# A change to a kernel

A Trainium2 kernel in Tile. Each change is traced through the code before it is run; then its result is given, and at the end why.

## The inputs

From the reference program:

~~~python
D_MODEL = 1024
BATCH = 1
SEQ = 1024
DEPTH = 1
GRID_W = 64
MEM_LEN = 256
ML_HEADS = 4
ML_WIDTH = D_MODEL // 2
ML_DIM = ML_WIDTH // ML_HEADS
ML_CHUNK = 128
NA_HEADS = 8
NA_WIDTH = D_MODEL - ML_WIDTH
NA_DIM = NA_WIDTH // NA_HEADS
NA_ROWS = 8
NA_COLS = 16
XA_HEADS = 4
XA_DIM = D_MODEL // XA_HEADS
D_FF = 128 * ((8 * D_MODEL // 3 + 127) // 128)
IN_COLS = 4 * ML_WIDTH + 4 * ML_HEADS + 3 * NA_WIDTH
DN_ALPHA = (2.0 * DEPTH) ** 0.25
DN_BETA = (8.0 * DEPTH) ** -0.25
LN_EPS = 1e-5
kernel_name = "hybrid_mlstm_natten_encoder"
_drawn_inputs = setup_inputs
def setup_inputs(seed: int = 0) -> dict:
    key = jax.random.key(seed)
    ks = jax.random.split(key, 28)
    L = DEPTH
    nrm = lambda k, shape: jax.random.normal(k, shape, jnp.float32)
    fb = jnp.linspace(3.0, 6.0, ML_HEADS, dtype=jnp.float32)
    f_fwd = 4 * ML_WIDTH + ML_HEADS
    f_bwd = 4 * ML_WIDTH + 3 * ML_HEADS
    b_in = 0.02 * nrm(ks[5], (L, IN_COLS))
    b_in = b_in.at[:, f_fwd:f_fwd + ML_HEADS].add(fb).at[:, f_bwd:f_bwd + ML_HEADS].add(fb)
    return {
        'x': nrm(ks[0], (BATCH, SEQ, D_MODEL)),
        'mem': nrm(ks[1], (BATCH, MEM_LEN, D_MODEL)),
        'ln_in_w': 1.0 + 0.02 * nrm(ks[2], (D_MODEL,)),
        'ln_in_b': 0.02 * nrm(ks[3], (D_MODEL,)),
        'w_in': nrm(ks[4], (L, D_MODEL, IN_COLS)) * D_MODEL ** -0.5,
        'b_in': b_in,
        'ml_norm_w': 1.0 + 0.02 * nrm(ks[6], (L, ML_WIDTH)),
        'na_rpb': 0.02 * nrm(ks[7], (L, NA_HEADS, 2 * NA_ROWS - 1, 2 * NA_COLS - 1)),
        'w_mix_out': nrm(ks[8], (L, D_MODEL, D_MODEL)) * (D_MODEL ** -0.5 * DN_BETA),
        'b_mix_out': 0.02 * nrm(ks[9], (L, D_MODEL)),
        'ln1_w': 1.0 + 0.02 * nrm(ks[10], (L, D_MODEL)),
        'ln1_b': 0.02 * nrm(ks[11], (L, D_MODEL)),
        'w_xq': nrm(ks[12], (L, D_MODEL, D_MODEL)) * D_MODEL ** -0.5,
        'w_xkv': nrm(ks[13], (L, D_MODEL, 2 * D_MODEL)) * D_MODEL ** -0.5,
        'w_xo': nrm(ks[14], (L, D_MODEL, D_MODEL)) * (D_MODEL ** -0.5 * DN_BETA),
        'b_xo': 0.02 * nrm(ks[15], (L, D_MODEL)),
        'ln2_w': 1.0 + 0.02 * nrm(ks[16], (L, D_MODEL)),
        'ln2_b': 0.02 * nrm(ks[17], (L, D_MODEL)),
        'w_up': nrm(ks[18], (L, D_MODEL, 2 * D_FF)) * D_MODEL ** -0.5,
        'b_up': 0.02 * nrm(ks[19], (L, 2 * D_FF)),
        'w_dw': nrm(ks[20], (L, 3, 2 * D_FF)) * 3.0 ** -0.5,
        'b_dw': 0.02 * nrm(ks[21], (L, 2 * D_FF)),
        'w_down': nrm(ks[22], (L, D_FF, D_MODEL)) * (D_FF ** -0.5 * DN_BETA),
        'b_down': 0.02 * nrm(ks[23], (L, D_MODEL)),
        'ln3_w': 1.0 + 0.02 * nrm(ks[24], (L, D_MODEL)),
        'ln3_b': 0.02 * nrm(ks[25], (L, D_MODEL)),
    }
def setup_inputs(seed=0):
    import zlib
    import numpy as np
    out = dict(_drawn_inputs(seed))
    spreads = {}
    factors = {'ml_norm_w': 21.518,
     'na_rpb': 171.859,
     'b_mix_out': 11.62,
     'ln1_w': 2.793,
     'ln1_b': 2.737,
     'b_xo': 3.286,
     'ln2_w': 2.724,
     'ln2_b': 2.698,
     'b_up': 6.462,
     'b_dw': 6.243,
     'b_down': 13.011,
     'ln3_w': 23.203,
     'ln3_b': 22.851}
    for name, (base, spread) in spreads.items():
        noise = np.random.default_rng([zlib.crc32(name.encode()), seed]).standard_normal(out[name].shape)
        drawn = base * np.exp(spread * noise) if base else spread * noise
        out[name] = jnp.asarray(drawn.astype(out[name].dtype))
    for name, factor in factors.items():
        out[name] = (out[name] * factor).astype(out[name].dtype)
    return out
~~~

## The kernel

This version passes the check below. Parts that the changes do not touch are left out, as marked.

~~~python
from contextlib import ExitStack, nullcontext
from functools import partial
import concourse.bass as bass
import concourse.tile as tile
from concourse import mybir
from concourse._compat import with_exitstack
F32 = mybir.dt.float32
F32R = mybir.dt.float32r
BF = mybir.dt.bfloat16
F16 = mybir.dt.float16
I32 = mybir.dt.int32
AF = mybir.ActivationFunctionType
OP = mybir.AluOpType
PSUM = bass.MemoryType.PSUM
D = 1024
SEQ = 1024
MEM = 256
NT = 8
FF = 2816
NFF = FF // 128
ALPHA = 2.0 ** 0.25
EPS = 1e-5
WP = 1088
BIG = 1e30
def mix(tc, anchor, main, total, fill, ftotal, lag, start=None):
    done = fdone = 0.0
    anchor[0] = start
    names = []
    more = True
    for cost in main:
        done += cost
        names.append(anchor[0])
        at = names[-1 - lag] if len(names) > lag else None
        while more and fdone / ftotal < done / total and at is not None:
            with tc.issue_after(at.ins):
                c = next(fill, None)
            if c is None:
                more = False
            else:
                fdone += c
    run(fill)
def run(gen):
    for _ in gen:
        pass
@with_exitstack
def encoder(ctx, tc, I, out):
    nc = tc.nc
    V, A, G, T, S = nc.vector, nc.scalar, nc.gpsimd, nc.tensor, nc.sync
    anchor = [None]
# ... lines 50 to 52 left out
    vecs = ctx.enter_context(tc.tile_pool(name="vecs", bufs=1, reuse_waits="tile"))
    wp = ctx.enter_context(tc.tile_pool(name="weights", bufs=1, reuse_waits="tile"))
    xp = ctx.enter_context(tc.tile_pool(name="acts", bufs=1, reuse_waits="tile"))
# ... lines 56 to 58 left out
    SET = dict(tk="XXYYYZ", cl="X", xk="X", xv="X", st="X", stb="Y", s="Y", mem="XXYYYZ", cu="XXYYYZ", G="Z", num="Y", o="X", S="Y", xq="X", pv="X", S2="XXYYYZ",
               fill="ZX", out="XXYYYZ", z="XXYYYZ", mx=["tp"], my="Y", dx=["tp", "tp", "X", "X"], zw="YYYZ", dn=["tp", "tp", "X", "X", "Y", "Y", "Y", "Z"])
# ... lines 61 to 84 left out
    G.affine_select(ident, ident, pattern=[[-1, 128]], compare_op=OP.not_equal, fill=1.0, base=0,
# ... lines 86 to 94 left out
    def wload(src, a, b, eng=None, raw=None):
        n = a * b
        if raw is None:
# ... lines 98 to 101 left out
        S.dma_start(r3, src)
        A.activation(hi[:, :n], r3, AF.Copy)
        (eng or G).tensor_tensor(lo[:, :n], r3, hi[:, :n].bitcast(F32), OP.subtract)
        return (hi[:, :n].rearrange("p (a b) -> p a b", a=a), lo[:, :n].rearrange("p (a b) -> p a b", a=a))
    def wload16(src, a, b, s, pool=False, raw=None):
        if raw is None:
            raw = wp.tile([128, WP], F32, name="wraw", tag="wraw", bufs=2)[:, :a * b]
        hi, lo = (wp.tile([128, a * b], F16, name=t, tag=t, bufs=5) for t in ("whi", "wlo"))
        S.dma_start(raw, src)
        if pool:
            A.activation(hi, raw, AF.Copy, scale=s)
            G.tensor_scalar(raw, raw, s, None, op0=OP.mult)
            G.tensor_tensor(lo, raw, hi, OP.subtract)
# ... lines 115 to 139 left out
        V.tensor_scalar(p.bitcast(I32), b.bitcast(I32), 0x7F800000, None, op0=OP.bitwise_and)
# ... lines 141 to 145 left out
        V.tensor_reduce(b, pb, axis=mybir.AxisListType.X, op=OP.max)
    def scale_of(cols, e, name="mx"):
        am = col()
        V.tensor_reduce(am, cols, axis=mybir.AxisListType.X, op=OP.max)
# ... lines 150 to 159 left out
    def split16(hi, lo, src, s):
        A.activation(hi, src, AF.Copy, scale=s)
        return V.scalar_tensor_tensor(lo, src, s, hi, op0=OP.mult, op1=OP.subtract)
    def survey_gen(pool, src, tag):
        for ap, i in src:
# ... lines 165 to 178 left out
    def split(hi, lo, src):
        A.activation(hi, src, AF.Copy)
        V.tensor_tensor(lo, src, hi.bitcast(F32), OP.subtract)
    eased = [None]
    def ln_tile(r, w_t, b_t, small, late=False, hold=None, eps=EPS, parts=1, pieces=2):
        st = small.tile([128, pieces, 6], F32, name="lnst", tag=f"lnst{pieces}", bufs=3 if pieces == 2 else 1)
        with (tc.issue_after(hold.ins) if hold is not None else nullcontext()):
# ... lines 186 to 192 left out
        if late and w_t is None:
            return V.tensor_scalar(r, r, mv[:, 0:1], rs[:, 0:1], op0=OP.subtract, op1=OP.mult)
        if late:
            for i in range(parts):
                c = slice(i * D // parts, (i + 1) * D // parts)
                V.scalar_tensor_tensor(r[:, c], r[:, c], mv[:, 0:1], w_t[:, c], op0=OP.subtract, op1=OP.mult)
# ... lines 199 to 201 left out
        A.activation(r, r, AF.Identity, scale=rs[:, 0:1], bias=rs[:, 1:2])
        if w_t is None:
# ... lines 204 to 207 left out
    def to_T(h, dst, tt):
        dh, dl = dst[tt // 4]
# ... lines 210 to 215 left out
    def to_T16(h, dst, tt, s):
        hi, lo = dst[tt // 4]
# ... lines 218 to 223 left out
    with ExitStack() as ca:
        yml = None
        with ExitStack() as cm:
# ... lines 227 to 229 left out
            gates = ml.tile([128, NT, 16], F32, name="gates")
# ... lines 231 to 253 left out
            def chunk_gen(src, n, out, raw=None):
                if raw is None:
                    raw = [wp.tile([128, WP], F32, name="wraw", tag="wraw", bufs=2)[:, :4 * n] for i in range(2)]
                for i in range(2):
                    S.dma_start(raw[i], src[i])
# ... lines 259 to 270 left out
                out.append(([tuple(t_.rearrange("p (k c) -> p k c", k=4) for t_ in (h[i], l[i])) for i in range(2)], c))
# ... lines 272 to 275 left out
            for t_, cm_, st_ in ((triU, -1, 1), (triL, 1, -1)):
                G.memset(t_, 1.0)
                G.affine_select(t_, t_, pattern=[[st_, 128]], compare_op=OP.is_ge, fill=0.0, base=0,
# ... lines 279 to 282 left out
            def gate_gen():
# ... lines 284 to 295 left out
                V.tensor_tensor(lf, lf, tmp, OP.subtract)
# ... lines 297 to 304 left out
                for d in range(2):
                    V.tensor_tensor(dv(g_sb, d), iv[d], dv(a_sb, d), OP.subtract)
# ... lines 307 to 348 left out
                A.activation(ir, Mr, AF.Exp, scale=-1.0, bias=mcol)
# ... lines 350 to 355 left out
                V.tensor_tensor(ekw, g_sb, u_sb, OP.subtract)
                A.activation(ekw, ekw, AF.Exp)
                V.tensor_tensor(dec, pb[:, 0:64], u_sb, OP.subtract)
# ... lines 359 to 367 left out
            def cu_prep(u, home=None):
# ... lines 369 to 383 left out
                if home is not None:
                    t_ = home()
# ... lines 386 to 391 left out
                G.tensor_tensor(S3, A11, A21, OP.subtract)
                G.tensor_tensor(S2, S1, A11, OP.subtract)
                G.tensor_tensor(S4, A12, S2, OP.subtract)
# ... lines 395 to 397 left out
                for i, src in enumerate((S1, S2, S3, S4)):
                    split16(sh_[:, i * 512:i * 512 + 512], sl[:, i * 512:i * 512 + 512], src, s)
# ... lines 400 to 407 left out
            def cu_take(u, ps, row, a, add):
                f = 2 * (u % 2) + row
                i = f + (4 if u < 2 else 0)
                for hf in range(2):
                    dst = qk[hf][1 if u < 2 else 0][:, f].rearrange("p (j a t) -> p a j t", a=2, t=128)[:, a]
                    src = ps.rearrange("p (j t) -> p j t", t=128)[:, 2 * hf:2 * hf + 2]
                    if add:
                        V.scalar_tensor_tensor(dst, src, cu[u][1], dst, op0=OP.mult, op1=OP.add)
                    else:
                        A.activation(dst, src, AF.Identity, scale=cu[u][1], bias=bsc[:, i:i + 1])
            def units_gen(first):
# ... lines 419 to 421 left out
                for u in range(4):
                    next(nxt, None)
                    X, Z, W = bank("cu"), bank("cu"), bank("cu")
# ... lines 425 to 451 left out
            with ExitStack() as c2:
# ... lines 453 to 462 left out
                with ExitStack() as c1:
# ... lines 464 to 467 left out
                    def load_x(tt):
                        if tt < NT:
# ... lines 470 to 474 left out
                    def split_w(n):
                        if n < 16 and n not in got:
                            hi, lo = (wp.tile([128, 1024], F32R, name=t_, tag=t_, bufs=5) for t_ in ("whi", "wlo"))
                            A.activation(hi, wr4[:, n % 4], AF.Copy)
                            (G if n % 2 else V).tensor_tensor(lo, wr4[:, n % 4], hi.bitcast(F32), OP.subtract)
# ... lines 480 to 495 left out
                    def norm_a(tt):
                        if tt < NT:
                            ln_tile(xs[tt], lnw, lnb, smallA)
                            S.dma_start(h0_d[tt * 128:(tt + 1) * 128, :], xs[tt])
                    def norm_b(tt):
                        if tt >= NT:
# ... lines 502 to 510 left out
                    def rows(items):
                        o = 0
                        for dst, name, n in items:
# ... lines 514 to 517 left out
                        for dst, name, n in items:
                            for a in range(0, n, 512):
# ... lines 520 to 522 left out
                                (V.tensor_copy if a else partial(A.activation, func=AF.Copy))(dst[:, a:a + m], ps)
# ... lines 524 to 612 left out
                def tsum_gen(pool):
                    for k in range(4):
                        for hf in range(2):
# ... lines 616 to 618 left out
                            G.tensor_tensor(T1, g("B12", 0), g("B11", 0), OP.subtract)
                            G.tensor_tensor(T1, T1, g("B12", 1), OP.add)
                            G.tensor_tensor(T1, T1, g("B11", 1), OP.subtract)
                            G.tensor_tensor(T3, g("B22", 0), g("B12", 0), OP.subtract)
                            G.tensor_tensor(T3, T3, g("B22", 1), OP.add)
                            G.tensor_tensor(T3, T3, g("B12", 1), OP.subtract)
                            G.tensor_tensor(T2, g("B22", 0), T1, OP.subtract)
                            G.tensor_tensor(T2, T2, g("B22", 1), OP.add)
                            G.tensor_tensor(T4, g("B21", 0), T2, OP.subtract)
                            G.tensor_tensor(T4, T4, g("B21", 1), OP.add)
                            yield
                            for n, src in (("T1", T1), ("T2", T2), ("T3", T3), ("T4", T4)):
                                A.activation(g(n, 0), src, AF.Copy)
                                V.tensor_tensor(g(n, 1), src, g(n, 0), OP.subtract)
# ... lines 633 to 680 left out
                with ExitStack() as c1:
# ... lines 682 to 691 left out
                    for c in range(4):
                        w, ic = cw[2 + c]
                        for tt in range(NT):
# ... lines 695 to 721 left out
                            if tt % 2:
                                with tc.issue_after(d.ins):
# ... lines 724 to 728 left out
            mw = cm.enter_context(tc.tile_pool(name="mw", bufs=1, reuse_waits="tile"))
# ... lines 730 to 745 left out
            def state(c, d, kw, prev, new, name):
                for hp in range(2):
                    ps = bank(name)[:, :258].rearrange("p (h e) -> p h e", h=2)
                    for i in range(2):
                        anchor[0] = T.matmul(ps[:, i, :], kw[:, 2 * hp + i, :], Vc(c)[:, 2 * hp + i, :], start=True,
                                             stop=True)
                    for i in range(2):
                        h = 2 * hp + i
                        k = d * 32 + c * 4 + h
                        if prev is None:
# ... lines 756 to 763 left out
            def back_gen():
                for i in range(3):
                    cbt.append(vecs.tile([128, D], F32, name=f"vec{i}", tag=f"vec{i}"))
                cbt.append(mw.tile([128, 903], F32, name="cb3"))
# ... lines 768 to 773 left out
            def prep(c):
# ... lines 775 to 779 left out
                for d in range(2):
# ... lines 781 to 783 left out
                    for h in range(4):
                        A.activation(E[:, h, :], E[:, h, :], AF.Exp, scale=-1.0,
                                     bias=g_sb[:, k0 + h:k0 + h + 1])
                    s_ = 1 - 2 * d
                    G.affine_select(E, E, pattern=[[0, 4], [s_, 128]], compare_op=OP.is_ge, fill=0.0,
                                    base=0, channel_multiplier=-s_)
                    Es.append(E)
# ... lines 791 to 795 left out
                    Qs.append(q2)
# ... lines 797 to 805 left out
            wc, cb = {}, {}
            def col_load(n):
                if n < 8:
# ... lines 809 to 811 left out
                    cb[n] = raw, h, l, bound_of([raw], [h.bitcast(BF)])
            def col_split(n):
                if n < 8:
                    raw, h, l, l1 = cb.pop(n)
# ... lines 816 to 818 left out
            def col_gen(todo):
# ... lines 820 to 822 left out
                for i, a in todo:
# ... lines 824 to 830 left out
                    V.tensor_scalar(e, ps, c, bsc[:, 8 + i:9 + i], op0=OP.mult, op1=OP.add)
                    if a == 0:
                        col_split(n + 1)
                    else:
                        col_load(n + 2)
                    S.dma_start(nqk_d[i].rearrange("p (j a t) -> p a j t", a=2, t=128)[:, a],
                                e.rearrange("p (j t) -> p j t", t=128))
                    yield 1
            bg = back_gen()
            for n, _ in enumerate(units_gen(cu0)):
                if n >= 14:
                    next(bg, None)
            run(bg)
            prep(0)
            gram(0)
            yml = tuple(t.rearrange("p (k t) -> p k t", k=4) for t in slot("X1"))
            def ml_gen():
                Cf = None
                kw = k_weighted(0, 0)
                for c in range(NT):
                    cs = slice(c * 128, (c + 1) * 128)
                    mo, Es, Qs = pre.pop(c)
                    if c < 7:
                        prep(c + 1)
                    yield 0
                    hm = mw.tile([128, 4, 128], F32, name="hm", tag="hm", bufs=2)
                    for d in range(2):
                        k0 = d * 32 + c * 4
                        Cs = Cf if d == 0 else partial(Cb, c)
                        for hp in range(2):
                            ps = bank("num")[:, :258].rearrange("p (h e) -> p h e", h=2)
                            for i in range(2):
                                h = 2 * hp + i
                                T.matmul(ps[:, i, :], Es[d][:, h, :], Vc(c)[:, h, :], start=True, stop=Qs[d] is None)
                                if Qs[d] is not None:
                                    anchor[0] = T.matmul(ps[:, i, :], Qs[d][:, h, :], Cs(h), start=False,
                                                         stop=True)
                            dn = mw.tile([128, 2], F32, name="dn", bufs=4)
                            V.scalar_tensor_tensor(dn, ps[:, :, 128], -1.0, dmin[:, k0 + 2 * hp:k0 + 2 * hp + 2],
                                                   op0=OP.mult, op1=OP.max)
                            V.tensor_tensor(dn, ps[:, :, 128], dn, OP.max)
                            V.reciprocal(dn, dn)
                            for i in range(2):
                                h = 2 * hp + i
                                if d == 0:
                                    A.activation(hm[:, h, :], ps[:, i, :128], AF.Copy, scale=dn[:, i:i + 1])
                                else:
                                    V.scalar_tensor_tensor(hm[:, h, :], ps[:, i, :128], dn[:, i:i + 1], hm[:, h, :],
                                                           op0=OP.mult, op1=OP.add)
                        yield 1.8
                    if c < 7:
                        Ct = mw.tile([128, 4, 129], F32, name="Cf", tag="Cf", bufs=2)
                        Cn = partial(lambda t_, h: t_[:, h, :], Ct)
                        state(c, 0, kw, Cf, Cn, "st")
                        Cf = Cn
                        gram(c + 1)
                        kw = k_weighted(c + 1, 0) if c < 6 else None
                    yield 2.3
                    st = mw.tile([128, 4, 6], F32, name="hst", bufs=2)
                    mv = mw.tile([128, 4, 2], F32, name="hmv", bufs=2)
                    for h in range(4):
                        V.bn_stats(st[:, h, :], hm[:, h, :])
                    for h in range(4):
                        V.bn_aggr(mv[:, h, :], st[:, h, :])
                    rs = mw.tile([128, 4], F32, name="hrs", bufs=2)
                    V.tensor_scalar(rs, mv[:, :, 1], EPS, None, op0=OP.add)
                    G.tensor_tensor(rs, rs, mhalf, OP.pow)
                    nb = mw.tile([128, 4], F32, name="hnb", bufs=2)
                    V.scalar_tensor_tensor(nb, mv[:, :, 0], -1.0, rs, op0=OP.mult, op1=OP.mult)
                    for h in range(4):
                        A.activation(hm[:, h, :], hm[:, h, :], AF.Identity, scale=rs[:, h:h + 1], bias=nb[:, h:h + 1])
                    V.tensor_tensor(hm, hm, mo.rearrange("p (h t) -> p h t", h=4), OP.mult)
                    pt = tbank()
                    for h in range(4):
                        T.transpose(pt[:, h, :], hm[:, h, :], ident)
                    split(yml[0][:, :, cs], yml[1][:, :, cs], pt)
                    yield 0.5
            cg = col_gen([(i, a) for i in corder for a in range(2)])
            next(cg)
            mix(tc, anchor, ml_gen(), 48.3, cg, 12, 3)
# ... lines 911 to 917 stand in the diff
                    rs[tt] = wp.tile([128, WP], F32, name="wraw", tag="wraw", bufs=2)[:, :D]
                elif home is not None:
                    rs[tt] = home(tt)
                else:
                    rs[tt] = work.tile([128, D], F32, name="r", tag="r", bufs=rbufs)
                S.dma_start(rs[tt], res[tt * 128:(tt + 1) * 128, :])
            load_r(todo[0])
            if late:
                load_r(todo[1])
            yield 0
            done, begun = [], {}
            def part(ps, tt, ch, ks):
                for k in ks:
                    yh, yl = y(k, tt)
                    wh, wl = w[k]
                    cc = slice(ch * 512, ch * 512 + 512)
                    mm3(ps, yh, yl, wh[:, 0, cc], wl[:, 0, cc], k == 0, k == 3)
            for tt in todo[:lead]:
                for ch in range(2):
                    begun[tt, ch] = bank(name)
                    part(begun[tt, ch], tt, ch, range(3))
            for n, tt in enumerate(todo):
                if n + 1 < NT and not late:
                    load_r(todo[n + 1])
                r = rs.pop(tt)
                for ch in range(2):
                    if (tt, ch) in begun:
                        ps = begun[tt, ch]
                        part(ps, tt, ch, (3,))
                    else:
                        ps = bank(name)
                        part(ps, tt, ch, range(4))
                    rc = r[:, ch * 512:ch * 512 + 512]
                    if bias is not None:
                        V.scalar_tensor_tensor(rc, rc, alpha, ps, op0=OP.mult, op1=OP.add)
                    else:
                        V.tensor_tensor(rc, ps, rc, OP.add)
                    if done and ch == 0:
                        S.dma_start(*done.pop())
# ... lines 957 to 962 stand in the diff
                    done.append((dst[tt * 128:(tt + 1) * 128, :], r))
                    if not late or n == NT - 1:
                        S.dma_start(*done.pop())
                if after is not None:
                    yield from after(tt, r)
        wA = out_w("w_mix_out", 0, (None, V, None, V))
        yna = tuple(t.rearrange("p (k t) -> p k t", k=4) for t in slot("X2"))
        with ExitStack() as cn:
            nw = cn.enter_context(tc.tile_pool(name="nw", bufs=1, reuse_waits="tile"))
            masks = vecs.tile([128, D], F32, name="vec0", tag="vec0").bitcast(BF)[:, :1920]
            G.dma_start(masks, I["na_mask"])
            mo_ = {}
            o = 0
            for ct in range(3):
                for R in (8, 12):
                    mo_[ct, R] = masks[:, o:o + R * 32].rearrange("p (r c) -> p r c", c=32)
                    o += R * 32
            tabs = {}
            def tab_tiles(ct):
                for rt, R in ((0, 8), (1, 12), (3, 8)):
                    tabs[ct, rt] = nw.tile([128, R, 32], F32, name=f"tb{ct}_{rt}")
            def q_tiles(i):
                return tuple(nw.tile([128, 4, 128], F32R, name=f"qs{n}{i}") for n in "hl")
            tab_tiles(0)
            qs = [q_tiles(0)]
            tab_tiles(1)
            wide1 = nw.tile([128, 12, 48], F32, name="wide")
            tab_tiles(2)
            qs += [q_tiles(1), q_tiles(2)]
            for n_, w_, b_ in (("qr", 1024, 2), ("kr", 1024, 2), ("kh", 1024, 2), ("r", 1024, 2)):
                nw.tile([128, w_], F32, name=n_, tag=n_, bufs=b_)
            for (a_, b_), e_ in zip(qs, (V, G, G)):
                e_.memset(a_.bitcast(F32), 0.0)
                e_.memset(b_.bitcast(F32), 0.0)
            CB = [0, 8, 24, 32]
            vload = [None]
            GSLOT = (0, 1, 4, 7)
            BG = ((0, 0, 2), (2, 0, 3), (5, 1, 4), (8, 2, 4))
            def pv_gen(p, cb, vt, PT):
                po = bank("o").rearrange("p (g t) -> p g t", g=4)
                for b in range(4):
                    s0, g0, g1 = BG[b]
                    for h in range(2):
                        hs = slice(h * 64, h * 64 + 64)
                        anchor[0] = T.matmul(po[hs, g0:g1, hs], vt[:, b, hs], PT[:, s0:s0 + g1 - g0, hs], start=b == 0,
                                             stop=b == 3, skip_group_check=True)
                    yield 1
                for h in range(2):
                    hs = slice(h * 64, h * 64 + 64)
                    src = po[hs, :, hs].rearrange("p g (r c) -> p g r c", c=16)
                    oh, ol = (y[hs, p, :].rearrange("p (g r c) -> p g r c", r=4, c=64)
                              [:, :, :, cb * 16:cb * 16 + 16] for y in yna)
                    split(oh, ol, src)
            def na_gen():
                late = None
                n = 0
                for p in range(4):
                    if p % 2:
                        wide = wide1
                    else:
                        wide = vecs.tile([128, D], F32, name="vec1", tag="vec1")[:, :576].rearrange(
                            "p (r c) -> p r c", r=12)
                    S.dma_start(wide, I["na_wide"][p])
                    if p == 0:
                        qr = vecs.tile([128, D], F32, name="vec2", tag="vec2").rearrange("p (r c) -> p r c", c=64)
                        kr = wp.tile([128, WP], F32, name="wraw", tag="wraw", bufs=2)[:, :D].rearrange(
                            "p (r c) -> p r c", c=64)
                    else:
                        qr = nw.tile([128, 16, 64], F32, name="qr", tag="qr", bufs=2)
                        kr = nw.tile([128, 16, 64], F32, name="kr", tag="kr", bufs=2)
                    S.dma_start(qr, nqk_d[p].rearrange("p (r c) -> p r c", c=64))
                    S.dma_start(kr, nqk_d[4 + p].rearrange("p (r c) -> p r c", c=64))
                    for cb in range(4):
                        ct = (0, 1, 1, 2)[cb]
                        k0 = CB[cb]
                        if cb != 2:
                            for rt, R, dk0 in ((0, 8, 4), (1, 12, 0), (3, 8, 0)):
                                tb = tabs[ct, rt]
                                x0 = (16, 8, 0)[ct]
                                G.tensor_tensor(tb, mo_[ct, R], wide[:, dk0:dk0 + R, x0:x0 + 32], OP.subtract)
                        qh, ql = qs[n % 3]
                        n += 1
                        for h in range(2):
                            hs = slice(h * 64, h * 64 + 64)
                            src = qr[hs, :, cb * 16:cb * 16 + 16].rearrange("p (g r) c -> p g r c", r=4)
# ... lines 1048 to 1054 stand in the diff
                            for c in (slice(0, 32), slice(32, 64)):
                                A.activation(kh[:, :, c], kr[:, :, c], AF.Copy)
                                (G if p else V).tensor_tensor(kl[:, :, c], kr[:, :, c], kh[:, :, c].bitcast(F32),
                                                              OP.subtract)
                        vt = nw.tile([128, 4, 128], F32, name="vt", tag="vt", bufs=3)
                        for g in range(4):
                            vload[0] = S.dma_start(vt[:, g, :],
                                        bass.AP(tensor=nv_d.tensor, offset=nv_d.offset + (g * 256 + k0) * 512 + p * 128,
# ... lines 1063 to 1068 stand in the diff
                            mm3(ps, qh[:, g, :], ql[:, g, :], kh[:, r0:r0 + R, k0:k0 + 32],
                                kl[:, r0:r0 + R, k0:k0 + 32], True, True)
                            P = nw.tile([128, 384], F32, name="P", tag="P", bufs=5)
                            mn = nw.tile([128, 2], F32, name="mn", bufs=6)
                            V.tensor_tensor_reduce(P[:, :nk], ps, tabs[ct, rt].rearrange("p r c -> p (r c)"), 1.0, BIG,
                                                   OP.add, OP.min, mn[:, 0:1])
                            A.activation(P[:, :nk], P[:, :nk], AF.Exp, scale=-1.0, bias=mn[:, 0:1],
                                         accum_out=mn[:, 1:2])
                            V.reciprocal(mn[:, 1:2], mn[:, 1:2])
                            V.tensor_scalar(P[:, :nk], P[:, :nk], mn[:, 1:2], None, op0=OP.mult)
                            yield 1
                            nb = R // 4
                            pt = tbank()
                            for b in range(nb):
                                T.transpose(pt[:, b, :], P[:, b * 128:(b + 1) * 128], ident)
                            A.activation(PT[:, GSLOT[g]:GSLOT[g] + 2 * nb - 1:2], pt[:, :nb, :], AF.Copy)
                            if late is not None:
                                next(late)
                        if late is not None:
                            run(late)
                        late = pv_gen(p, cb, vt, PT)
                yield 0
# ... lines 1091 to 1108 stand in the diff
        f16 = lambda t: t.bitcast(F16)
        def evict_wb(q, dst, src, wb, i):
            w, b = wb[:, i:i + 1], wb[:, 8 + i:9 + i]
            if q == 0 or i < 6:
                A.activation(dst, src, AF.Identity, scale=w, bias=b)
            else:
                V.tensor_scalar(dst, src, w, b, op0=OP.mult, op1=OP.add)
        Kq = [yp.tile([128, 8192], F16, name=f"kq{n}", tag=t).rearrange("p (k c) -> p k c", k=8)
              for n, t in enumerate(("Yh", "Yl"))]
        for n in range(2):
            for q in range(2):
                S.dma_start(Kq[n][:, 4 * q:4 * q + 4], kq_d[n, :, 4 * q:4 * q + 4])
        inx = col(3)
        V.tensor_scalar(inx[:, 0:1], scales["o"][1], sv_, 2.0 ** -9, op0=OP.mult, op1=OP.mult)
        V.tensor_scalar(inx[:, 1:2], inx[:, 0:1], ALPHA, None, op0=OP.mult)
        V.tensor_scalar(inx[:, 2:3], inx[:, 0:1], inx[:, 0:1], EPS, op0=OP.mult, op1=OP.mult)
        alx, epx = inx[:, 1:2], inx[:, 2:3]
        todo = [0, 2, 1, 3, 4, 6, 5, 7]
        rs, hT, probs, rq, holds, stores = {}, {}, {}, [], [], []
        cC = ExitStack()
        ck = cC.enter_context(tc.tile_pool(name="wkC", bufs=1, reuse_waits="tile"))
        def to_hT(ck, n, r):
            hT[n] = ck.tile([128, 2, 8, 128], F16, name="h1T", tag="h1T", bufs=2)
            hl = ck.tile([128, 2, D], F16, name="h1s", tag="h1s", bufs=2)
            split16(hl[:, 0], hl[:, 1], r, s1)
            for i in range(2):
                S.dma_start_transpose(hT[n][:, i], hl[:, i])
        rt2 = cb_.enter_context(tc.tile_pool(name="raws", bufs=1, side="right", reuse_waits="tile"))
        raws = [0]
        def raw8(shape=[128, 2 * D]):
            i = raws[0] % 3
            raws[0] += 1
            return rt2.tile(shape, F32, name=f"two{i}") if i < 2 else pools["ur"].tile(shape, F32, name="ur")
        rtx = ExitStack()
        rt = rtx.enter_context(tc.tile_pool(name="rtiles", bufs=1, side="right", reuse_waits="tile"))
        two = {}
        def home(tt):
            n = todo.index(tt)
            if n < 4:
                if n % 2 == 0:
                    two[n // 2] = rt2.tile([128, 2 * D], F32, name=f"two{n // 2}")
                rs[n] = two[n // 2][:, n % 2 * D:n % 2 * D + D]
            else:
                rs[n] = rt.tile([128, D], F32, name=f"r{n}")
            return rs[n]
        with ExitStack() as cB:
            lw, lb = vec(0, "ln1_w"), vec(1, "ln1_b")
            p1, s1 = pow2(ln_bound(lw, lb)[1], 14)
            cs_, ncs = col(), col()
            V.tensor_scalar(cs_, p1, scales["q"][0], 2.0 ** -23, op0=OP.mult, op1=OP.mult)
            V.tensor_tensor(cs_, cs_, pk, OP.mult)
            V.tensor_scalar(ncs, cs_, -1.0, None, op0=OP.mult)
            bxo = vec(2, "b_xo")
            wb2 = small.tile([128, 16], F32, name="wb2")
            S.dma_start(wb2, I["ln2_c"])
            bup = small.tile([128, 2 * NFF], F32, name="bup")
            S.dma_start(bup, I["b_up"])
            m2 = col(3)
            V.tensor_reduce(m2[:, 0:1], wb2[:, 0:8], axis=mybir.AxisListType.X, op=OP.max, apply_absolute_value=True)
            V.tensor_reduce(m2[:, 1:2], wb2[:, 8:16], axis=mybir.AxisListType.X, op=OP.max, apply_absolute_value=True)
            V.scalar_tensor_tensor(m2[:, 2:3], m2[:, 0:1], float(D) ** 0.5, m2[:, 1:2], op0=OP.mult, op1=OP.add)
            ph, sh = scale_of(m2[:, 2:3], 12)
            V.tensor_scalar(wb2, wb2, sh, None, op0=OP.mult)
            holds = []
            def after1(tt, r):
                holds.append(ln_tile(r, None, None, small, hold=holds[-1] if holds else None))
                V.tensor_tensor(r, r, lw, OP.mult)
                G.tensor_tensor(r, r, lb, OP.add)
                if tt == todo[1]:
                    to_hT(ck, 0, rs[0])
                if tt == todo[4]:
                    to_hT(ck, 1, rs[1])
                yield 1
            run(out_half(wB, ylk(yna), part0_d, None, None, "out", after1, todo=todo, home=home, lead=3))
        Bh = f16(xp.tile([128, 4096], F32, name="Bh", tag="X2h")).rearrange("p (n q k t) -> p n q k t", n=2, q=2, k=4)
        B1s = xp.tile([128, 4096], F32, name="Bf", tag="X2l").rearrange("p (i q k t) -> p i q k t", i=4, q=2, k=4)
        Bop = {"B11": (Bh[:, 0, 0], Bh[:, 1, 0]), "B21": (Bh[:, 0, 1], Bh[:, 1, 1])}
        def sum_homes():
            T24, T13 = (f16(xp.tile([128, 4096], F32, name="T" + t, tag=t)).rearrange("p (n k t) -> p n k t", n=4, k=4)
                        for t in ("X1h", "X1l"))
# ... lines 1189 to 1193 left out
        def to_B1(r, tt):
            o = slice(tt // 2 * 128, tt // 2 * 128 + 128)
            pts = []
            for q in range(2):
# ... lines 1198 to 1200 left out
                pts.append(pt)
            B1 = B1s[:, tt // 2]
            spare = lambda i: vecs.tile([128, D], F32, name=f"spare{i}", tag=f"vec{i}")
            if tt % 2:
                if tt == todo[-1]:
                    r = spare(1)
                dst = [r[:, i * 512:i * 512 + 512].rearrange("p (k t) -> p k t", k=4) for i in range(2)]
            else:
                dst = [B1[:, q] for q in range(2)]
            for q in range(2):
                for k in range(4):
                    i = 4 * q + k
                    evict_wb(q, dst[q][:, k], pts[q][:, k], wb2, i)
            if tt % 2 == 0:
                for q in range(2):
                    A.activation(Bh[:, 0, q, :, o], B1[:, q], AF.Copy)
                    V.tensor_tensor(Bh[:, 1, q, :, o], B1[:, q], Bh[:, 0, q, :, o], OP.subtract)
                return
            return dst
        def to_B2(dst, tt):
# ... lines 1221 to 1224 left out
            e12, e22 = dst
            if tt == todo[-2]:
                yl = yp.tile([128, 4096], F32, name="ysum", tag="Yl")
            t12, t34 = ((yl[:, i * 1024:i * 1024 + 1024] if tt == todo[-2] else
# ... lines 1229 to 1231 left out
            def pair(n, src):
                h, l = (t[:, :, o] for t in Bop[n])
                a = A.activation(h, src, AF.Copy)
                b = (G if n in ("B22", "T3") and tt not in todo[-2:] else V).tensor_tensor(l, src, h, OP.subtract)
                return a, b
            V.tensor_tensor(T1, e12, B1[:, 0], OP.subtract)
            V.tensor_tensor(T2, e22, T1, OP.subtract)
            pair("T2", T2)
            pair("T1", T1)
            V.tensor_tensor(T3, e22, e12, OP.subtract)
            if tt not in todo[-2:]:
                pair("B22", e22)
            pair("T3", T3)
            V.tensor_tensor(T4, B1[:, 1], T2, OP.subtract)
            ends = pair("T4", T4)
            if tt in todo[-2:]:
# ... lines 1248 to 1258 left out
        def scores(ck, n):
# ... lines 1260 to 1263 left out
            for ch in range(2):
# ... lines 1265 to 1271 left out
                for h in range(2 * ch, 2 * ch + 2):
                    o = h % 2 * 256
                    A.activation(P[:, h * 256:h * 256 + 256], ps[:, o:o + 256], AF.Exp, scale=cs_, bias=mn[:, h:h + 1],
# ... lines 1275 to 1282 left out
        early = f16(xp.tile([128, 4096], F32, name="PTe", tag="X1h")).rearrange("p (i c) -> p i c", i=4)
        def to_PT(hl, n):
            i = 2 if n == NT - 1 else n % 2
            t = (early[:, n] if n < 2 else f16(vecs.tile([128, D], F32, name=f"vec{i}", tag=f"vec{i}"))).rearrange(
# ... lines 1287 to 1290 left out
        def out_d(n, lag=1):
            r, t, tt = rs.pop(n), probs.pop(n), todo[n]
# ... lines 1293 to 1299 left out
            holds.append(ln_tile(r, None, None, small, hold=holds[-1] if holds else None, late=n == NT - 1, eps=epx))
            stores.append(S.dma_start(h2_d[tt * 128:(tt + 1) * 128, :], r))
            rq.append((r, tt))
# ... lines 1303 to 1318 left out
        class Units:
# ... lines 1320 to 1338 left out
            def home(self, v):
# ... lines 1340 to 1343 left out
            def sums(self, v):
# ... lines 1345 to 1349 left out
                G.tensor_tensor(S2, S1, A11, OP.subtract)
                G.tensor_tensor(S3, A11, A21, OP.subtract)
                G.tensor_tensor(S4, A12, S2, OP.subtract)
            def split_A(self, v):
                ah, sh_, al, sl = self.home(v)
# ... lines 1355 to 1360 left out
            def split_S(self, v):
                _, sh_, _, sl = self.home(v)
# ... lines 1363 to 1381 left out
        V.tensor_scalar(bxo, bxo, 1.0 / ALPHA, None, op0=OP.mult)
# ... lines 1383 to 1385 left out
        for n in range(NT - 1):
# ... lines 1387 to 1389 left out
            if n + 2 < NT:
                to_hT(ck, n + 2, rs[n + 2])
                G.tensor_tensor(rs[n + 2], rs[n + 2], bxo, OP.add)
            if 0 < n < NT - 2:
# ... lines 1394 to 1402 left out
        to_PT(P, NT - 1)
# ... lines 1404 to 1410 left out
        o5, o6, o7 = out_d(NT - 3), out_d(NT - 2, 9), out_d(NT - 1, 9)
# ... lines 1412 to 1425 left out
        tt = rq[0][1]
        t = to_B1(*rq.pop(0))
        next(o7)
        with tc.issue_after(stores[-1].ins):
            units.load(2)
        run(o7)
        with tc.issue_after(eased[0].ins):
            ends = to_B2(t, tt)
        with tc.issue_after(ends[0].ins), tc.issue_after(ends[1].ins):
            units.bound(2, junk)
        with rtx:
            X, Z, W = {}, {}, {}
            for v in range(2):
                X[v], Z[v] = bank("z"), bank("z")
                if rq and v == 1:
                    ends = to_B(*rq.pop(0))
                    with tc.issue_after(ends[1].ins):
# ... lines 1443 to 1449 left out
        with ExitStack() as cE:
# ... lines 1451 to 1461 left out
            def post(v):
                cs = []
                for a in range(2):
                    C, j = Cs[2 * (v % 3) + a], a * NFF + v
                    c = cbuf[:, 2 * (v % 2) + a]
                    A.activation(c, C[:, 1:SEQ + 1], AF.Identity, scale=wdw[:, 1, j:j + 1], bias=bdw[:, j:j + 1])
                    V.scalar_tensor_tensor(c, C[:, 0:SEQ], wdw[:, 0, j:j + 1], c, op0=OP.mult, op1=OP.add)
                    V.scalar_tensor_tensor(c, C[:, 2:SEQ + 2], wdw[:, 2, j:j + 1], c, op0=OP.mult, op1=OP.add)
                    cs.append(c)
# ... lines 1471 to 1481 left out
            def take(v, what):
# ... lines 1483 to 1487 left out
                if what == "m1":
                    return A.activation(g0, j4(X[v]), AF.Identity, scale=c, bias=bg)
                elif what == "C11":
                    V.scalar_tensor_tensor(g0, j4(Z[v]), c, g0, op0=OP.mult, op1=OP.add)
                elif what == "u2":
                    return A.activation(g1, j4(X[v]), AF.Identity, scale=c, bias=bg)
                elif what == "u3":
                    A.activation(u1, j4(X[v]), AF.Identity, scale=c, bias=bu)
                elif what == "C22":
                    V.scalar_tensor_tensor(u1, j4(W[v]), c, u1, op0=OP.mult, op1=OP.add)
                elif what == "C21":
                    A.activation(u0, j4(X[v]), AF.Identity, scale=c, bias=bu)
# ... lines 1500 to 1503 left out
            for v, i in ((8, 20), (11, 21), (14, 9), (17, 13)):
                due[v].append(i)
            turns = [0]
            def survey_down(i):
                t = sv[turns[0] % 2]
                turns[0] += 1
                with tc.issue_after(loaded.ins):
# ... lines 1511 to 1535 left out
            def a_sums(m, i, s):
# ... lines 1537 to 1544 left out
                if m == 0:
                    V.tensor_tensor(t[:, 0], o, o8, OP.subtract)
                    V.tensor_tensor(t[:, 1], t[:, 0], e, OP.subtract)
                else:
                    V.tensor_tensor(t[:, 0], e, o, OP.subtract)
                    V.tensor_tensor(t[:, 1], e8, o8, OP.subtract)
                    V.tensor_tensor(t[:, 1], t[:, 1], t[:, 0], OP.subtract)
# ... lines 1552 to 1554 left out
            def b_form(name, home):
                n = FORMS[name]
                BF_[name] = []
                for q in range(2):
# ... lines 1559 to 1562 left out
                    h, l = home[q]
# ... lines 1564 to 1588 left out
            for v in range(NFF):
# ... lines 1590 to 1595 left out
                if v > 1:
                    first = take(v, "m1")
                    with tc.issue_after(first.ins):
# ... lines 1599 to 1623 left out
                with tc.issue_after(second.ins):
# ... lines 1625 to 1637 left out
                if v > 0:
                    posts.append(post(v - 1))
# ... lines 1640 to 1664 left out
        with ExitStack() as cF:
# ... lines 1666 to 1668 left out
            def into(banks, a, c, how):
                for j in range(4):
                    t = C[4 * a + j][:, c * 512:c * 512 + 512]
                    if how in (OP.add, OP.subtract):
# ... lines 1673 to 1677 left out
            V.tensor_scalar(inv[:, 1:2], inv[:, 0:1], ALPHA, None, op0=OP.mult)
# ... lines 1679 to 1711 left out
            with tc.issue_after(lo.ins):
# ... lines 1713 to 1722 left out
            def rest(n, eng, r):
# ... lines 1724 to 1728 left out
            for n in range(6):
                rest(n, G, wp.tile([128, WP], F32, name="wraw", tag="wraw", bufs=2)[:, :D])
# ... lines 1731 to 1733 left out
            into(X4, 1, 1, OP.subtract)
# ... lines 1735 to 1739 left out
            for n in range(6, 8):
                rest(n, V, two_r[:, n % 2 * D:n % 2 * D + D])
            for tt in order:
# ... lines 1743 to 1751 left out
                ln_tile(r, lw, lb, small, late=last, eps=ep, parts=2 if last else 1, pieces=4 if last else 2)
# ... lines 1753 to 1756 left out
def layout(inputs):
# ... lines 1758 to 1811 left out
    for s in start:
        okc = (kc >= s) & (kc < s + 16)
        for R in (8, 12):
# ... lines 1815 to 1819 left out
            ms.append(np.concatenate([m, m]))
# ... lines 1821 to 1833 left out
~~~

## The check

Each version is built for the chip and then run in the instruction-level simulator with its race detector on. The run must end, and the outputs must be finite and agree with the reference within bounds. A version can fail by a data race, a semaphore race, a deadlock, NaN or inf, wrong values, a read of memory that it has not written, or a refusal by the build. The simulator fills memory that was never written with NaN and refuses most reads of bytes that still belong to an earlier tile. Tile gives a tile its slot at its first write; tiles of one tag take their slots in the order in which the code first writes them, while other ready work may be reordered; a deadlock over slots is found when the kernel is built.

## Change 1, to the kernel above

~~~diff
--- before.py
+++ after.py
@@ -911,7 +911,7 @@
         def out_w(wname, k0, engs=(None,) * 4, raws=(None,) * 4):
             return [wload(I[wname][(k0 + k) * 128:(k0 + k + 1) * 128, :], 1, 1024, engs[k], raws[k])
                     for k in range(4)]
-        def out_half(w, y, res, dst, work, name, after=None, bias=None, rbufs=3, early=False, alpha=ALPHA, todo=range(NT), home=None, late=False, lead=0):
+        def out_half(w, y, res, dst, work, name, after=None, bias=None, rbufs=3, early=False, alpha=ALPHA, todo=range(NT), home=None, late=False, lead=0, held=None):
             rs = {}
             def load_r(tt):
                 if tt == 0 and early:
@@ -957,6 +957,9 @@
                     if late and ch == 1 and 0 < n < NT - 1:
                         load_r(todo[n + 1])
                     yield 1
+                if held is not None and n < 2:
+                    held.append((dst[tt * 128:(tt + 1) * 128, :], r))
+                    continue
                 if bias is not None:
                     G.tensor_tensor(r, r, bias, OP.add)
                 if dst is not None:
@@ -1048,7 +1051,7 @@
                             oh = qh[hs, :, h * 64:h * 64 + 64].rearrange("p g (r c) -> p g r c", c=16)
                             ol = ql[hs, :, h * 64:h * 64 + 64].rearrange("p g (r c) -> p g r c", c=16)
                             A.activation(oh, src, AF.Copy)
-                            (V if n < 2 else G).tensor_tensor(ol, src, oh.bitcast(F32), OP.subtract)
+                            rest = (V if n < 2 else G).tensor_tensor(ol, src, oh.bitcast(F32), OP.subtract)
                         if cb == 0:
                             kh = nw.tile([128, 16, 64], F32R, name="kh", tag="kh", bufs=2)
                             kl = kr.bitcast(F32R)
@@ -1063,6 +1066,12 @@
                                                 ap=[[64 * 512, 4], [512, 32], [1, 128]]))
                         PT = nw.tile([128, 10, 128], F32, name="PT", tag="PT", bufs=2)
                         for g in range(4):
+                            if p == 0 and cb == 2 and g == 0:
+                                with tc.issue_after(rest.ins):
+                                    for d, r in held:
+                                        G.tensor_tensor(r, r, bmo, OP.add)
+                                for d, r in held:
+                                    S.dma_start(d, r)
                             r0, R, rt = ((0, 8, 0), (0, 12, 1), (4, 12, 1), (8, 8, 3))[g]
                             nk = R * 32
                             ps = bank("S")[:, :nk]
@@ -1091,18 +1100,18 @@
                 run(late)
             def ylk(y):
                 return lambda k, tt: (y[0][:, k, tt * 128:(tt + 1) * 128], y[1][:, k, tt * 128:(tt + 1) * 128])
-            wB = []
+            wB, held = [], []
             bmo = nw.tile([128, D], F32, name="bmo")
             def out_a():
                 yield from out_half(wA, ylk(yml), h0_d, part0_d, nw,
-                                    "fill", bias=bmo, rbufs=2, early=True, late=True)
+                                    "fill", bias=bmo, rbufs=2, early=True, late=True, held=held)
                 with tc.issue_after(vload[0].ins):
                     wB.extend(out_w("w_mix_out", 4, (V, None, V, None)))
             oa = out_a()
             S.dma_start(bmo, bcast_row(I["b_mix_out"], D))
-            for _ in range(5):
+            for _ in range(4):
                 next(oa)
-            mix(tc, anchor, na_gen(), 64.0, oa, 15.0, 1)
+            mix(tc, anchor, na_gen(), 64.0, oa, 16.0, 1, anchor[0])
     with ExitStack() as cb_:
         yp = cb_.enter_context(tc.tile_pool(name="yp", bufs=1, reuse_waits="tile"))
         small = cb_.enter_context(tc.tile_pool(name="smallB", bufs=1, reuse_waits="tile"))
~~~

### Trace

1. The diff, hunk by hunk.
- Hunk 1: `out_half` gains the parameter `held=None`.
- Hunk 2: for `n < 2` with `held` given, the pair (DRAM slice of `dst`, tile `r`) is appended to `held`, and `continue` skips the bias add, `done.append`, the store and `after`. It touches tags `wraw` (bufs=2) and `r` (bufs=2 in `nw`), and `part0_d`.
- Hunk 3: the result of the `ol` subtract is bound to the name `rest`.
- Hunk 4: at p=0, cb=2, g=0 of `na_gen`, GpSimd adds `bmo` to each held `r` behind `rest`, then `S.dma_start(d, r)` stores each one.
- Hunk 5: `held = []` is passed to `out_half`; priming drops from 5 to 4 `next(oa)`; `ftotal` goes from 15.0 to 16.0; `mix` gets `start=anchor[0]`.

2. Yields of `out_a`. There is one `yield 0`, then `yield 1` per channel, two per tile, 16 in all; `lead=0` and `after=None`. The old priming of 5 consumed `yield 0` and n=0, n=1 fully, leaving 12. The new priming of 4 consumes `yield 0`, (n0,ch0), (n0,ch1), (n1,ch0), leaving 13. The old `ftotal` 15.0 differs from 12; it serves only as the pacing ratio `fdone / ftotal`, and the closing `run(fill)` drains the remainder together with the `wB` loads. With 13 below 16, `fdone / 16` reaches at most 0.81 and the generator ends inside the loop or in `run(fill)`.

3. State after priming. `load_r(0)` takes the branch `tt == 0 and early`, a `wraw` slot; `late` loads tile 1 into the first `r` slot. The fourth `next` resumes after (n0,ch1), appends tile 0 to `held`, continues, and traces (n1,ch0). So `held` has one entry when `mix` starts.

4. Is tile 1 in `held` before hunk 4 runs? `main` yields 1 per g, 16·4 = 64, matching `total`. `names` gets one entry per yield; with lag 1, `at = names[-2]` once there are two entries.
- Yield 1 (p0,cb0,g0): `at` is None, no fill.
- Yield 2: `at = names[0]`. `mix` sets `anchor[0] = start` before the generator body starts, and `late` is None during cb=0, so `pv_gen` has not touched the anchor; `names[0]` is the last matmul anchored in `ml_gen`, not None. 0/16 < 2/64, so one fill: (n1,ch1), which also traces `load_r(2)`. fdone=1, and 0.0625 < 0.031 is false.
- Yields 3, 4: 0.0625 < 0.047 false, 0.0625 < 0.0625 false.
- Yield 5 (cb1,g0): 0.0625 < 0.078, `at = names[3]`, not None. The fill appends tile 1 to `held`, continues, and traces (n2,ch0). fdone=2.
- Yields 6 to 8: 0.125 < 0.125 is false at 8.
- Hunk 4 is traced after yield 8 and before yield 9. `held` holds tiles 0 and 1.
Both tiles are added and stored once, after both of their channel writes `V.scalar_tensor_tensor(rc, rc, alpha, ps, ...)`. Nothing is appended later, since n ≥ 2 from then on.

5. Stores for the other tiles. `done` is empty at n=1, n=2, so `if done and ch == 0` is skipped. At n=2 the bias add runs and `done.append` follows; n=3 ch0 pops it. At n=7, ch0 pops tile 6, and `n == NT - 1` stores tile 7. Tiles 0, 1 come from `held`, tiles 2 to 7 from `done`: all eight row blocks of `part0_d` are written before the second `out_half` is traced.

6. Slots of tag `r`, bufs=2. Tile 1 holds slot A until its held store; tile 2 takes slot B at yield 2. `load_r(3)` is traced in (n2,ch1), the fill at yield 9 (0.125 < 0.141), after hunk 4. It waits for slot A, freed by the store of tile 1, which is traced earlier on the same queue `S`. That store needs the GpSimd add, which needs `rest`, `bmo` and the n=1 writes; none needs tile 3. `load_r(4)` in (n3,ch1) needs slot B, whose store is traced at (n3,ch0) just before it. A dummy `nw.tile(... tag="r")` is never written and predates the change. No cycle forms here.

7. Slots of tag `wraw`, bufs=2. Tile 0 now holds one slot until cb=2. At p=0, `kr` takes a `wraw` slot and serves as `kl` through cb=3. Before these, `out_w("w_mix_out", 0, ...)` used four raws in `wload` (allocation lines left out), each freed by its Copy and subtract. Tile 0 and `kr` are two live tiles in two slots. `kr` needs the slot not held by tile 0, freed by a `wA` split independent of `na_gen`. The next `wraw` writes are the `wB` loads at the end of `out_a`, after both are released in trace order. Does slot rotation make `kr` wait on tile 0? Tile 0 still holds its slot then, so with two slots `kr` takes the other one.

8. The new ordering edges. `with tc.issue_after(rest.ins)` puts the two adds behind `rest`. At cb=2, `n` is 3 after `n += 1`, so `rest` ran on G, the engine of the adds. `rest` reads `qr` and `qs[2]`'s `oh`, first used here; it depends on the `qr` load and a Copy on A. It is traced before the adds, so the edge points backwards. The fills at yields 2 and 5 are queued behind `start`, traced earlier. `rest` is local to `na_gen` and assigned on every cb before use; the later `def rest` lives in the enclosing scope and is not shadowed for its own callers.

9. Operands. `G.tensor_tensor(r, r, bmo, OP.add)` has all operands in SBUF, fp32 [128, 1024], which GpSimd may access. `bmo` is written by `S.dma_start(bmo, ...)` before priming; `bmo` and `held` are bound before `na_gen()` first runs. Tile tracks the read of `bmo` after its DMA, the add after the V writes, and the store after the add. On GpSimd the first add follows `rest`, and the second add is on a different tile. `wA` lives in `whi`/`wlo` (bufs=5) and its use ends with n=7 as before; the last fill comes near yield 49 to 53 and the `wB` loads follow `vload[0]`, which is set at cb=0. No tile is added, so space is unchanged.

10. Weighing. The values are unchanged, since the same add and store happen later. The riskiest new access is the held loop, which would miss tile 1 if it were appended late; `start=anchor[0]` gives fills at yields 2 and 5, and `held.append` for n=1 precedes cb=2. The longer hold on the `r` slot is closed by hunk 4 being traced before `load_r(3)`, and that on the `wraw` slot by `kr` taking the other one. The forecast is a pass.

Verdict before the run: it passes the check (chance of passing: 85 in 100).

### Result

The version passed the check.

## Why change 1 passed

A near version produced NaN or inf:

~~~text
NonfiniteError: part0_73 has 131072 nan elements, 100%
~~~

From that version to this one:

~~~diff
--- before.py
+++ after.py
@@ -1067,6 +1067,5 @@
                         PT = nw.tile([128, 10, 128], F32, name="PT", tag="PT", bufs=2)
                         for g in range(4):
-                            if p == 0 and cb == 1 and g == 2:
-                                print("HELD", len(held))
+                            if p == 0 and cb == 2 and g == 0:
                                 with tc.issue_after(rest.ins):
                                     for d, r in held:
@@ -1113,5 +1112,5 @@
             for _ in range(4):
                 next(oa)
-            mix(tc, anchor, na_gen(), 64.0, oa, 16.0, 1)
+            mix(tc, anchor, na_gen(), 64.0, oa, 16.0, 1, anchor[0])
     with ExitStack() as cb_:
         yp = cb_.enter_context(tc.tile_pool(name="yp", bufs=1, reuse_waits="tile"))
~~~

The rule comes from the code. The loop `for d, r in held` runs once, at trace time, and it is the only store of tiles 0 and 1 to `part0_d`. Both tiles must be in `held` when it is traced. Priming appends only tile 0; tile 1 needs two fills from `mix`, and a fill requires `at is not None`.

In the passing version `mix(..., 1, anchor[0])` makes `names[0]` a real instruction. The fills come at yields 2 and 5, and the loop at `cb == 2 and g == 0` follows yield 8.

In the near version `start` was None. Among the printed lines (`mm3` is left out), `pv_gen` first sets `anchor[0]` after yield 5, so `names[5]` is the first real entry and, with lag 1, the first fill comes at yield 7. The loop at `cb == 1 and g == 2` was traced after yield 6 with tile 0 alone. Tile 1 was appended later and never stored. The message's 131072 NaN elements are 128 × 1024, one row block of `part0`, likely rows 128 to 255 as loaded by the second `out_half`.

By the same count either differing line alone fills `held` in time (not run). The simulator pass settles nothing about the chip.

The trace in hindsight. Step 4 decided it: fills at yields 2 and 5 put tile 1 in `held` before the loop after yield 8.

Step 2, "the closing `run(fill)` drains the remainder together with the `wB` loads", is false for both versions: with the old 15.0 the `next` at yield 52 traces `wB` inside the loop; in this version the 13th fill comes at yield 49, and the `next` at yield 53 traces `wB` inside the loop.

Step 9, "`vload[0]`, which is set at cb=0", gives only its first assignment, not the load that `wB` follows: it is reassigned at every `vt` load, and at yield 53 holds the last one of p=3, cb=1.

Step 7 (`wload` raws, slot choice), step 9's `whi`/`wlo` home for `wA` and step 4's "last matmul anchored in `ml_gen`" rested on left-out lines. The build and run settle the `r` and `wraw` slot doubts.

To carry over. When a store is moved out of one generator into a list that another generator drains once at trace time, step the interleaving driver by hand, including its lag and any None anchor that blocks fills, and confirm every entry is appended before the drain is traced.
